# A change to a kernel

A Trainium2 kernel in Tile for eight cores. Each change is traced through the code before it is run; then its result is given, and at the end why.

## The inputs

From the reference program:

~~~python
D_MODEL = 1024
BATCH = 1
SEQ = 256
DEPTH = 1
DEC_BATCH = 1
DEC_SEQ = 2048
PAST_LEN = 256
GRID_W = 64
N_HEADS_A = 8
HEAD_DIM = 64
W_A = N_HEADS_A * HEAD_DIM
W_B = 512
CONV_K = 31
CONV_PAD = CONV_K // 2
WIN_R_MAX = 8
WIN_C = 16
EPS = 1e-6
PROJ_SPLITS = (W_A, 2 * W_A, 3 * W_A, 4 * W_A, 4 * W_A + 2 * W_B, 4 * W_A + 3 * W_B)
D_IN = 4 * W_A + 3 * W_B + 2 * D_MODEL
kernel_name = "gated_natten_conformer_prefix_diffusion"
_drawn_inputs = setup_float32
def setup_float32(seed: int = 0) -> dict:
    key = jax.random.key(0)
    ks = jax.random.split(key, 20)
    n = jax.random.normal
    f32 = jnp.float32
    return {
        "x_prompt": n(ks[0], (BATCH, SEQ, D_MODEL), f32),
        "x_sample": n(ks[1], (DEC_BATCH, DEC_SEQ, D_MODEL), f32),
        "cache_k": n(ks[2], (DEC_BATCH, DEPTH, PAST_LEN, N_HEADS_A, HEAD_DIM), f32),
        "cache_v": n(ks[3], (DEC_BATCH, DEPTH, PAST_LEN, N_HEADS_A, HEAD_DIM), f32),
        "c": n(ks[4], (DEC_BATCH, D_MODEL), f32),
        "c_ctx": n(ks[5], (D_MODEL,), f32),
        "rms_g": 1.0 + 0.1 * n(ks[6], (DEPTH, D_MODEL), f32),
        "w_ada": 0.5 * D_MODEL ** -0.5 * n(ks[7], (DEPTH, D_MODEL, 3 * D_MODEL), f32),
        "b_ada": 0.01 * n(ks[8], (DEPTH, 3 * D_MODEL), f32),
        "w_in": D_MODEL ** -0.5 * n(ks[9], (DEPTH, D_MODEL, D_IN), f32),
        "b_in": 0.01 * n(ks[10], (DEPTH, D_IN), f32),
        "rel_bias": 0.1 * n(ks[11], (DEPTH, N_HEADS_A, 2 * WIN_R_MAX - 1, 2 * WIN_C - 1), f32),
        "dw_w": CONV_K ** -0.5 * n(ks[12], (DEPTH, CONV_K, W_B), f32),
        "dw_b": 0.01 * n(ks[13], (DEPTH, W_B), f32),
        "ln_g": 1.0 + 0.1 * n(ks[14], (DEPTH, W_B), f32),
        "ln_b": 0.01 * n(ks[15], (DEPTH, W_B), f32),
        "w_proj_a": W_A ** -0.5 * n(ks[16], (DEPTH, W_A, D_MODEL), f32),
        "w_proj_b": W_B ** -0.5 * n(ks[17], (DEPTH, W_B, D_MODEL), f32),
        "w_out": D_MODEL ** -0.5 * n(ks[18], (DEPTH, D_MODEL, D_MODEL), f32),
        "final_g": 1.0 + 0.1 * n(ks[19], (D_MODEL,), f32),
    }
def setup_float32(seed=0):
    import zlib
    import numpy as np
    out = dict(_drawn_inputs(seed))
    spreads = {}
    factors = {'cache_k': 8.0,
     'cache_v': 7.398,
     'b_ada': 4.474,
     'b_in': 6.309,
     'rel_bias': 64.0,
     'dw_b': 8.0,
     'ln_g': 7.644,
     'ln_b': 64.0}
    for name, (base, spread) in spreads.items():
        noise = np.random.default_rng([zlib.crc32(name.encode()), seed]).standard_normal(out[name].shape)
        drawn = base * np.exp(spread * noise) if base else spread * noise
        out[name] = __import__('jax').numpy.asarray(drawn.astype(out[name].dtype))
    for name, factor in factors.items():
        out[name] = (out[name] * factor).astype(out[name].dtype)
    return out
def setup_inputs():
    return {k: jnp.asarray(v).astype(jnp.bfloat16) for k, v in setup_float32(0).items()}
~~~

## The kernel

This version passes the check below. Parts that the changes do not touch are left out, as marked.

~~~python
import concourse.bass as bass
import concourse.tile as tile
from concourse import mybir
from concourse.expressions_rust import smax, smin
from concourse.replica_groups import get_cc_xor_peer_info
BF = mybir.dt.bfloat16
F32 = mybir.dt.float32
I32 = mybir.dt.int32
AF = mybir.ActivationFunctionType
OP = mybir.AluOpType
AX = mybir.AxisListType
ALL = ("core_a", "core_b", "hbm")
GROUPS = [list(range(8))]
NEG = -1.0e30
EPS = 1e-6
KW = (0, 8, 24, 32)
def input_shard_spec():
    return {
        "w_ada": (None, None, ALL),
        "b_ada": (None, ALL),
        "rel_bias": (None, ALL, None, None),
        "cache_k": (None, None, None, ALL, None),
        "cache_v": (None, None, None, ALL, None),
    }
def kernel(tc, ins, outs):
    from contextlib import ExitStack
    with ExitStack() as ctx:
        _body(ctx, tc, ins, outs)
def _body(ctx, tc, ins, outs):
    nc = tc.nc
    V, S, P, T = nc.vector, nc.scalar, nc.gpsimd, nc.tensor
    ET = mybir.EngineType
    one = ctx.enter_context(tc.sbuf_pool(name="one", bufs=1))
    wp = ctx.enter_context(tc.sbuf_pool(name="wp", bufs=7))
    wk = ctx.enter_context(tc.sbuf_pool(name="wk", bufs=2))
    ps = ctx.enter_context(tc.psum_pool(name="ps", bufs=2))
    SYNC = mybir.DependencyInfo(mybir.DependencyClass.Sync, mybir.DependencyReason.DATA)
    def after(inst, dep):
        tc.add_manual_dep(inst.ins, dep.ins.name, SYNC, reason="bus order")
    def st(shape, dt, name, tag=None):
        return one.tile(shape, dt, name=name, tag=tag or name)
    def mm_ps(name="mmps"):
        return ps.tile([128, 512], F32, name=name, tag="mm", bufs=2)
    def s_ps(shape, dt, name="sps"):
        return ps.tile(shape, dt, name=name, tag="s", bufs=2)
    def pt_ps(shape, dt, name="ptps"):
        return ps.tile(shape, dt, name=name, tag="pt", bufs=1)
    def o_ps(shape, dt, name="ops"):
        return ps.tile(shape, dt, name=name, tag="o", bufs=1)
# ... lines 50 to 54 left out
    def wchunk(c0, name, dep=None):
        t = wp.tile([128, 8, 512], BF, name=name, tag="w")
        d = nc.sync.dma_start(out=t[:], in_=w_in_v[:, :, c0:c0 + 512])
        if dep is not None:
            after(d, dep)
        return t
    man = tc.manual_schedule()
    man.__enter__()
    modall = st([128, 8, 6], F32, "modall")
    modcc = tc.collective(replica_groups=GROUPS, shared_outs=[modall[:]], sems=1)
    cc = modcc.__enter__()
    rows = st([96, 128], BF, "rows")
    nc.sync.dma_start(out=rows[0:8, :], in_=ins["c"][0].rearrange("(k p) -> k p", p=128))
    nc.sync.dma_start(out=rows[8:16, :], in_=ins["c_ctx"][:].rearrange("(k p) -> k p", p=128))
    wada = st([128, 8, 384], BF, "wada", "tc")
    nc.sync.dma_start(out=wada[:], in_=ins["w_ada"][0].rearrange("(k p) n -> p k n", p=128))
    ident = st([128, 128], BF, "ident")
    V.memset(ident[:], 0.0)
# ... lines 73 to 81 left out
    S.dma_start(out=rows[16:19, :], in_=ins["b_ada"][0].rearrange("(k p) -> k p", p=128))
    S.dma_start(out=rows[19:27, :], in_=ins["rms_g"][0].rearrange("(k p) -> k p", p=128))
    wz = wk.tile([128, 1536], BF, name="wz", tag="sb", bufs=2)
    V.memset(wz[:, 0:640], 0.0)
    VC = st([128, 2, 65], BF, "VC")
# ... lines 87 to 91 left out
    for i in range(2):
        nc.sync.dma_start(out=xs[:, i, :], in_=xs_in[bass.ds(pid * 256 + 128 * i, 128), :])
    w_v = wp.tile([128, 8, 512], BF, name="w_v", tag="w")
    nc.sync.dma_start(out=w_v[:, 0:4, :], in_=w_in_v[:, 0:4, 1024:1536])
    xh = st([128, 1024], BF, "xh", "tx")
    V.memset(xh[32:64, :], 0.0)
# ... lines 98 to 102 left out
    tpad = nc.dram_tensor("tpad", [872], BF)
    nc.sync.dma_start(out=tpad[264:729].unsqueeze(0), in_=ins["rel_bias"][0, 0].rearrange("a b -> (a b)").unsqueeze(0))
    nc.sync.dma_start(out=tpad[0:264].unsqueeze(0), in_=zrow[:, 0:264])
    nc.sync.dma_start(out=tpad[729:872].unsqueeze(0), in_=zrow[:, 0:143])
    L = st([128, 640], BF, "L")
    nh = st([128, 3], F32, "nh")
# ... lines 109 to 123 left out
    S.dma_start(out=rows[27:35, :].rearrange("k (a p) -> k a p", a=2),
                in_=b_in[0:1024].rearrange("(a k p) -> k a p", a=2, p=64))
    S.dma_start(out=rows[35:71, :], in_=b_in[1024:5632].rearrange("(k p) -> k p", p=128))
    S.dma_start(out=rows[71:75, :], in_=ins["dw_b"][0].rearrange("(k p) -> k p", p=128))
    S.dma_start(out=rows[75:79, :], in_=ins["ln_g"][0].rearrange("(k p) -> k p", p=128))
    S.dma_start(out=rows[79:83, :], in_=ins["ln_b"][0].rearrange("(k p) -> k p", p=128))
    hc = st([128, 16], F32, "hc")
    V.tensor_scalar(hc[:], pv[:, 0:16], 0.5, None, OP.mult)
    sc = st([128, 2, 8], BF, "sc")
    V.scalar_tensor_tensor(sc[:].rearrange("p a b -> p (a b)"), th[:], 1.0, hc[:], OP.add, OP.mult)
    vecA = st([128, 27], F32, "vecA")
    pvb = s_ps([128, 128], BF, "pvb")
    T.transpose(pvb[:, 0:27], rows[0:27, :], ident[0:27, 0:27])
    V.tensor_copy(vecA[:], pvb[:, 0:27])
    def heat(n):
        ph = mm_ps("ph")
        for _ in range(n):
            T.matmul(ph[:], lhsT=wz[:, 0:128], rhs=wz[:, 128:640], start=True, stop=True)
    heat(6)
    pmod = pt_ps([128, 3, 2], F32, "pmod")
# ... lines 144 to 148 left out
    i_mod = V.tensor_tensor(modm[:], pmod[:], vecA[:, 16:19].unsqueeze(2).to_broadcast([128, 3, 2]), OP.add)
    inc = cc.remote_dma_broadcast_einops(modall[:], modm[:].rearrange("p a b -> p (a b)"),
                                         remote_sem=cc.sems[0], repeat="R p f -> S p R f")
    cc.wait_inc(cc.sems[0], inc, acquire=[modall[:]])
    modcc.__exit__(None, None, None)
    heat(13)
    after(nc.sync.dma_start(out=w_v[:, 4:8, :], in_=w_in_v[:, 4:8, 1024:1536]), i_mod)
    nc.sync.dma_start(out=L[:], in_=bass.AP(tpad[:].tensor, 0, [[31, 8], [1, 16], [1, 640]]))
    dwv = ins["dw_w"][0]
    nc.sync.dma_start(out=dwr[0:7, :, :], in_=dwv[0:28, :].rearrange("(a s) c -> a s c", s=4))
    nc.sync.dma_start(out=dwr[7:8, 0:3, :], in_=dwv[28:31, :].unsqueeze(0))
    w_q = wchunk(0, "w_q")
    w_k = wchunk(512, "w_k")
    ckt = st([128, 2, 2, 64], BF, "ckt")
    nc.sync.dma_start(out=ckt[:, :, 0, :], in_=ins["cache_k"][0, 0, :, 0, :].rearrange("(a p) d -> p a d", p=128))
    nc.sync.dma_start(out=VC[:, :, 0:64], in_=ins["cache_v"][0, 0, :, 0, :].rearrange("(a p) d -> p a d", p=128))
    def junk_t():
        return wk.tile([128, 1024], BF, name="junk", tag="pr", bufs=2)
# ... lines 167 to 178 left out
    for i in order:
        n = 94 if i == 2 else 128
        V.tensor_scalar(xn[0:n, i, :], xsrc[i], rstd[0:n, i:i + 1], None, OP.mult)
    pxs = [s_ps([128, 4, 512], BF, "px"), s_ps([128, 4, 512], BF, "px"),
           ps.tile([128, 1, 512], BF, name="px", tag="mm", bufs=2)]
    pxk = [(0, 0), (0, 1), (0, 2), (0, 3), (2, 0), (1, 0), (1, 1), (1, 2)]
    korder = (0, 5, 1, 2, 6, 3, 7, 4)
    for i in order:
        for k in korder:
            px, kk = pxs[pxk[k][0]], pxk[k][1]
            ksl = slice(128 * k, 128 * k + 128)
            if i < 2:
                T.transpose(px[:, kk, 62:318].rearrange("p (i r c) -> p r i c", i=2, c=32)[:, 2 * i:2 * i + 2],
                            xn[:, i, ksl], ident[:])
            else:
                T.transpose(px[:, kk, 0:62], xn[0:62, 2, ksl], ident[0:62, 0:62])
                T.transpose(px[:, kk, 318:348], xn[64:94, 2, ksl], ident[64:94, 64:94])
# ... lines 196 to 198 left out
                    pattern=[[0, 8], [-1, 16]], channel_multiplier=1)
    P.affine_select(out=cm[:, 0], in_=cm[:, 0], compare_op=OP.is_ge, fill=NEG, base=8,
                    pattern=[[1, 32]], channel_multiplier=-1)
    P.affine_select(out=cm[:, 0, 16:32], in_=cm[:, 0, 16:32], compare_op=OP.is_ge, fill=NEG, base=7 - 16,
                    pattern=[[-1, 16]], channel_multiplier=1)
    P.affine_select(out=cm[:, 1], in_=cm[:, 1], compare_op=OP.is_ge, fill=NEG, base=0,
                    pattern=[[1, 32]], channel_multiplier=-1)
    P.affine_select(out=cm[:, 1], in_=cm[:, 1], compare_op=OP.is_ge, fill=NEG, base=15,
                    pattern=[[-1, 32]], channel_multiplier=1)
    P.affine_select(out=cm[:, 2, 0:16], in_=cm[:, 2, 0:16], compare_op=OP.is_ge, fill=NEG, base=-8,
                    pattern=[[1, 16]], channel_multiplier=-1)
    P.affine_select(out=cm[:, 2], in_=cm[:, 2], compare_op=OP.is_ge, fill=NEG, base=23,
                    pattern=[[-1, 32]], channel_multiplier=1)
    for rt, lo, n, base, step, cmul in ((0, 0, 16, 15, 16, -1), (0, 0, 16, 112, -16, 1),
                                        (1, 0, 16, 15, 16, -1), (1, 12, 4, 112, -16, 1),
                                        (2, 4, 4, 15 - 64, 16, -1), (2, 0, 16, 176, -16, 1)):
        P.affine_select(out=rm[:, rt, lo:lo + n], in_=rm[:, rt, lo:lo + n], compare_op=OP.is_ge, fill=NEG,
                        base=base + step * lo, pattern=[[step, n]], channel_multiplier=cmul)
    bias = st([128, 3, 3, 768], BF, "bias")
    ones = st([128, 128], BF, "ones")
    P.memset(ones[:], 1.0 / 512)
    I4 = st([128, 32], BF, "I4")
    P.tensor_tensor(I4[:], ident[:, 0:32], ident[:, 32:64], OP.add)
    P.tensor_tensor(I4[:], I4[:], ident[:, 64:96], OP.add)
    P.tensor_tensor(I4[:], I4[:], ident[:, 96:128], OP.add)
    mtab = st([128, 2, 8], F32, "mtab")
    P.memset(mtab[:], 1.0)
    P.memset(mtab[:, 0, 0:1], 0.0)
    P.memset(mtab[:, 1, 7:8], 0.0)
    mk = st([128, 2], F32, "mk")
    P.tensor_copy(mk[:, 0:1], mtab[:, 0, bass.ds(pid, 1)])
    P.tensor_copy(mk[:, 1:2], mtab[:, 1, bass.ds(pid, 1)])
    Lr = L[:]
    def bias_flip(ct, off, D, rts):
        pb = s_ps([128, 512], F32, "pb")
        u0 = off + 1 + 31 * (D + 1)
        view = bass.AP(Lr.tensor, Lr.offset + u0, [list(Lr.ap[0]), [31, 16], [1, 32]])
        T.matmul(pb[:], lhsT=flip[:], rhs=view, start=True, stop=True)
        for rt in rts:
            j0 = 0 if rt == 0 else 4
            dst = bias[:, rt, ct, 32 * j0:512]
            V.tensor_tensor(dst, pb[:, 32 * j0:512], dst, OP.add)
    def mask(ct):
        for rt in range(3):
            j0 = 0 if rt == 0 else 4
            P.tensor_tensor(bias[:, rt, ct, 32 * j0:512].rearrange("p (a b) -> p a b", b=32),
                            rm[:, rt, j0:16].unsqueeze(2).to_broadcast([128, 16 - j0, 32]),
                            cmr[:, ct, :].unsqueeze(1).to_broadcast([128, 16 - j0, 32]), OP.add)
    pcm = o_ps([128, 96], F32, "pcm")
    T.matmul(pcm[:], lhsT=repm[:].rearrange("p a b -> p (a b)"), rhs=cm[:].rearrange("p a b -> p (a b)"),
             start=True, stop=True)
    cmr = st([128, 3, 32], F32, "cmr")
    S.copy(cmr[:].rearrange("p a b -> p (a b)"), pcm[:])
# ... lines 252 to 256 left out
    for k in range(8):
        px, kk = pxs[pxk[k][0]], pxk[k][1]
        if k < 5:
            V.tensor_scalar(hT[:, k, 62:348], px[:, kk, 62:348], s1[:, k, 0:1], mod[:, k, 0:1], OP.mult, OP.add)
            V.tensor_scalar(hT[:, k, 0:62], px[:, kk, 0:62], s1[:, k, 1:2], mod[:, k, 1:2], OP.mult, OP.add)
        else:
            S.activation(hT[:, k, 62:348], px[:, kk, 62:348], AF.Identity, bias=mod[:, k, 0:1], scale=s1[:, k, 0:1])
            S.activation(hT[:, k, 0:62], px[:, kk, 0:62], AF.Identity, bias=mod[:, k, 1:2], scale=s1[:, k, 1:2])
    vecB = st([128, 56], F32, "vecB")
    hvec = st([128, 56], F32, "hvec")
# ... lines 267 to 279 left out
    V.tensor_copy(vecB[:], pv2[:, 27:83])
    V.tensor_scalar(hvec[:], vecB[:], 0.5, None, OP.mult)
    V.tensor_scalar(bqks[:], bqk, qks[:, 0:1], None, OP.mult)
    ghb = st([128, 8, 2], BF, "ghb")
    V.tensor_scalar(ghb[:], mod[:, 16:24, :], 0.5, None, OP.mult)
    man.__exit__(None, None, None)
    man = tc.manual_schedule(engines={ET.PE, ET.SP, ET.Pool})
    man.__enter__()
    RQK = st([128, 8, 288], BF, "RQK")
    RV = st([64, 8, 288], BF, "RV")
    VV = st([64, 8, 288], BF, "VV", "tb")
    QK = st([128, 8, 288], BF, "QK", "ta")
    KC = st([128, 256], BF, "KC")
    w4 = st([128, 128], BF, "w4")
    W4 = st([128, 128, 32], BF, "W4", "tw")
    a2a = tc.collective(replica_groups=GROUPS, shared_outs=[RQK[:], RV[:]], sems=2)
    cc = a2a.__enter__()
    flips = [(ct, off, D, rts) for ct, off in enumerate((15, 7, -1)) for D, rts in ((3, (0, 1)), (-1, (2,)))]
    def natural(dst, src):
        return ((dst[:, 0:256].rearrange("p (r i c) -> p i r c", r=4, i=2),
                 src[:, 32:288].rearrange("p (i r c) -> p i r c", i=2, r=4)),
                (dst[:, 256:288], src[:, 0:32]))
    for m in range(4):
        p = mm_ps()
        for n, k in enumerate(korder):
            T.matmul(p[:, 0:288], lhsT=w_v[:, k, 128 * m:128 * m + 128], rhs=hT[:, k, 30:318],
                     start=(n == 0), stop=(n == 7))
        for e in range(2):
            psl = slice(64 * e, 64 * e + 64)
            for dst, src in natural(VV[:, 2 * m + e, :], p[psl]):
                if m % 2 == 0:
                    i_v = V.tensor_scalar(dst, src, bv[psl, m:m + 1], None, OP.add)
                else:
                    i_v = S.activation(dst, src, AF.Identity, bias=bv[psl, m:m + 1])
    mask(0)
    iv = cc.remote_dma_broadcast_einops(RV[:], VV[:], remote_sem=cc.sems[1], rearrange="R p S f -> S p R f")
    ue = st([128, 4, 352], BF, "ue", "t1c")
    P.memset(ue[:, :, 348:352], 0.0)
    VW = st([128, 34, 65], BF, "VW", "tv")
# ... lines 319 to 330 left out
    P.tensor_copy(dwg[:].rearrange("p g s c -> p s g c"), dwr[:].rearrange("p s (g c) -> p s g c", c=32))
    P.memset(bias[:, :, :, 512:768], 0.0)
    mask(1)
    mask(2)
# ... lines 335 to 337 left out
    for h in range(8):
        p = mm_ps()
        for k in range(8):
            for a, wt in ((0, w_q), (1, w_k)):
                T.matmul(p[64 * a:64 * a + 64, 0:288], lhsT=wt[:, k, 64 * h:64 * h + 64],
                         rhs=hT[:, k, 30:318], start=(k == 0), stop=(k == 7), skip_group_check=True)
        for dst, src in natural(QK[:, h, :], p):
            if h % 2 == 0:
                V.tensor_scalar(dst, src, bqk[:, h:h + 1], qks[:, 0:1], OP.add, OP.mult)
            else:
                i_qk = S.activation(dst, src, AF.Identity, bias=bqks[:, h:h + 1], scale=qks[:, 0:1])
        if h == 4:
            pkc = o_ps([128, 2, 128], BF, "pkc")
# ... lines 351 to 358 left out
        if 2 <= h:
            bias_flip(*flips[h - 2])
    cc.wait_inc(cc.sems[1], iv, acquire=[RV[:]])
    VA = st([64, 34, 128], BF, "VA", "tg")
    VAw = VA[:, 0:32, :].rearrange("p (s w) (r c) -> p w s r c", w=4, c=32)
    for w in range(4):
        eng = V if w % 2 == 0 else P
        eng.tensor_copy(VAw[:, w], RV[:, :, 0:256].rearrange("p s (r c) -> p s r c", c=64)[:, :, :, KW[w]:KW[w] + 32])
    P.tensor_copy(VA[:, 32:34, :].rearrange("p a (s c) -> p (a s) c", c=32), RV[:, :, 256:288])
    iq = cc.remote_dma_broadcast_einops(RQK[:], QK[:], remote_sem=cc.sems[0], rearrange="R p S f -> S p R f")
    cc.wait_inc(cc.sems[0], iq, acquire=[RQK[:]])
    a2a.__exit__(None, None, None)
    Klo = st([64, 8, 288], BF, "Klo", "tc")
    w_za = wchunk(1536, "w_za", i_qk)
# ... lines 373 to 378 left out
    def proj(wt, m, lo, n):
        p = mm_ps()
        for k in range(8):
            T.matmul(p[:, 0:n], lhsT=wt[:, k, 128 * m:128 * m + 128], rhs=hT[:, k, lo:lo + n],
                     start=(k == 0), stop=(k == 7))
        return p
    def glu_b(ct):
        p = proj(w_gb, ct, 0, 348)
        S.activation(tg[:, ct, :], p[:, 0:348], AF.Tanh, bias=hbgb[:, ct:ct + 1], scale=0.5)
    def glu_a(ct):
        p = proj(w_ga, ct, 0, 348)
# ... lines 390 to 407 left out
    def late_loads():
        wg[1] = wchunk(3584 + 512, "w_g1")
        late["wpb"] = wpb = wp.tile([128, 4, 1024], BF, name="wpb", tag="w")
# ... lines 411 to 423 left out
        for i in range(2):
            t = wp.tile([128, 4, 1024], BF, name="wo%d" % i, tag="w")
            nc.sync.dma_start(out=t[:], in_=wo_v[:, 4 * i:4 * i + 4, :])
            wo.append(t)
        late["wpa"] = wpa = wp.tile([128, 4, 1024], BF, name="wpa", tag="w")
# ... lines 429 to 431 left out
    def silu_col(wt, m, bcols, hb, out):
        p = proj(wt, m, 30, 288)
        h = wk.tile([128, 288], BF, name="zh", tag="zh", bufs=2)
        V.tensor_scalar(h[:], p[:, 0:288], bcols[:, m:m + 1], 0.5, OP.add, OP.mult)
        t = wk.tile([128, 288], BF, name="zt", tag="zt", bufs=2)
        S.activation(t[:], h[:], AF.Tanh)
        if out is szb:
            V.scalar_tensor_tensor(out[:, m, :], t[:], 1.0, h[:], OP.add, OP.mult)
        else:
            for e in range(2):
                V.scalar_tensor_tensor(out[:, 2 * m + e, :], t[64 * e:64 * e + 64], 1.0, h[64 * e:64 * e + 64],
                                       OP.add, OP.mult)
# ... lines 444 to 457 left out
    def ln_mean():
        uc = cv["uc"]
        pm = mm_ps()
        for ct in range(4):
            T.matmul(pm[:, 0:288], lhsT=ones[:], rhs=uc[:, ct, :], start=(ct == 0), stop=(ct == 3))
        cv["dc"] = dc = st([128, 4, 288], BF, "dc", "t1b")
        V.tensor_tensor(dc[:], uc[:], pm[:, 0:288].unsqueeze(1).to_broadcast([128, 4, 288]), OP.subtract)
        cv["dq"] = dq = st([128, 4, 288], BF, "dq", "t1c")
        S.activation(dq[:], dc[:], AF.Square)
# ... lines 467 to 471 left out
    def ln_var():
        dq = cv["dq"]
        pvv = mm_ps()
        for i, (lo, hi) in enumerate(toks):
            for ct in range(4):
                T.matmul(pvv[0:hi - lo, i:i + 1], lhsT=dq[:, ct, lo:hi], rhs=ones[:, 0:1], start=(ct == 0),
                         stop=(ct == 3), skip_group_check=True)
        V.tensor_scalar(vs[:, 0:2], pvv[:, 0:2], EPS, None, OP.add)
        V.tensor_scalar(vs[0:32, 2:3], pvv[0:32, 2:3], EPS, None, OP.add)
        P.tensor_tensor(vs[:], vs[:], nh[:], OP.pow)
        P.tensor_copy(vhi[:, 0, :], vs[:])
        P.tensor_tensor(vhi[:, 1, :], vs[:], vhi[:, 0, :], OP.subtract)
# ... lines 484 to 496 left out
    def ln_act():
        vh = cv["vh"]
        cv["tv"] = tv = st([128, 4, 288], BF, "tv", "t1b")
        S.activation(tv[:], vh[:], AF.Tanh)
        V.tensor_tensor(vh[:], vh[:], szb[:], OP.mult)
    def ln_fin():
        V.scalar_tensor_tensor(yb[:], cv["tv"][:], 1.0, cv["vh"][:], OP.add, OP.mult)
    def gate(j):
        if j == 8:
            cv["tgt"] = st([128, 16, 288], BF, "tgt", "tg")
        p = proj(wg[j // 4], j % 4, 30, 288)
        S.activation(cv["tgt"][:, j, :], p[:, 0:288], AF.Tanh, bias=hbg[:, j:j + 1], scale=0.5)
    segs = ((0, 160), (160, 288))
    def proj_b(sg, o0, no):
        if sg == 0 and o0 == 0:
            cv["m2"] = st([128, 8, 288], BF, "m2")
        lo, hi = segs[sg]
        n = hi - lo
        p = mm_ps()
        for i in range(no):
            for k in range(4):
                T.matmul(p[:, n * i:n * i + n], lhsT=late["wpb"][:, k, 128 * (o0 + i):128 * (o0 + i) + 128],
                         rhs=yb[:, k, lo:hi], start=(k == 0), stop=(k == 3))
        V.scalar_tensor_tensor(cv["m2"][:, o0:o0 + no, lo:hi], cv["tgt"][:, 8 + o0:8 + o0 + no, lo:hi], 1.0,
                               p[:, 0:n * no].rearrange("p (a b) -> p a b", b=n), OP.add, OP.mult)
# ... lines 522 to 538 left out
    def scale_wout():
        wos["t"] = t = st([128, 8, 1024], BF, "wos", "tu")
        for k in range(8):
            P.tensor_tensor(t[:, k, :], late["wo"][k // 4][:, k % 4, :], gs[:], OP.mult)
    kvp = st([32, 1024], BF, "kvp")
    def kv_rows():
        psk = pt_ps([32, 512], BF, "psk")
        for h in range(8):
            T.transpose(psk[:, 64 * h:64 * h + 64], QK[64:128, h, 256:288], ident[64:128, 64:128])
        S.copy(kvp[:, 0:512], psk[:])
        psv = o_ps([32, 512], BF, "psv")
        for h in range(8):
            T.transpose(psv[:, 64 * h:64 * h + 64], VV[:, h, 256:288], ident[0:64, 0:64])
        V.tensor_copy(kvp[:, 512:1024], psv[:])
# ... lines 553 to 568 left out
    def fill(n=1):
        for _ in range(n):
            if fillers:
                fillers.pop()[1]()
    QP = st([64, 8, 32], BF, "QP")
    V.tensor_copy(QP[:], RQK[0:64, :, 256:288])
    KP = st([64, 8, 32], BF, "KP")
    V.tensor_copy(KP[:], RQK[64:128, :, 256:288])
    V.tensor_copy(Klo[:, :, 0:256], RQK[64:128, :, 0:256])
    QT = st([128, 4, 256], BF, "QT")
    for w in range(4):
        for half in range(2):
            src = RQK[0:64, 4 * half:4 * half + 4, 0:256].rearrange("p s (r c) -> p s r c", c=64)[:, :, :, 16 * w:16 * w + 16]
            dst = QT[64 * half:64 * half + 64, w, 0:256].rearrange("p (s r c) -> p s r c", s=4, r=4)
            if half == 0:
                P.tensor_copy(dst, src)
            else:
                V.tensor_copy(dst, src)
    P.tensor_tensor(W4[:], I4[:].unsqueeze(1).to_broadcast([128, 128, 32]),
# ... lines 588 to 591 left out
    for q in range(3):
        n = 16 if q < 2 else 2
        pvw = pt_ps([128, 16, 64], BF, "pvw")
        for i in range(n):
            T.transpose(pvw[:, i, :], VA[:, 16 * q + i, :], ident[0:64, 0:64])
        if q == 1:
            S.copy(VW[:, 16 * q:16 * q + n, 0:64], pvw[:, 0:n, :])
        else:
            V.tensor_copy(VW[:, 16 * q:16 * q + n, 0:64], pvw[:, 0:n, :])
        fill(1)
    OT = st([64, 2304], BF, "OT", "ta")
    OTs = [OT[:, 0:1280].rearrange("p (a f) -> p a f", a=8), OT[:, 1280:2304].rearrange("p (a f) -> p a f", a=8)]
    ROs = [st([64, 8, 160], BF, "RO0"), st([64, 8, 128], BF, "RO1")]
    tiles = [("p", 0), ("p", 1)]
    for w in range(4):
        for b0 in range(2):
            tiles += [(b0, w), (b0 + 2, w)]
    state = [None] * len(tiles)
    ons = {}
    def stage_s(pair):
        seqs, post = [], []
        for i in (2 * pair, 2 * pair + 1):
            b, w = tiles[i]
            sp = s_ps([128, 1024], F32, "sp")
            seq = []
            seqs.append(seq)
            if b == "p":
                seq.append((sp[:, 0:256], QP[:].rearrange("p a b -> p (a b)")[:, 128 * w:128 * w + 128],
                            KP[:].rearrange("p a b -> p (a b)")))
                post.append((i, sp, None))
                continue
            half = b // 2
            psl = slice(64 * half, 64 * half + 64)
            lhs = QT[psl, w, 128 * (b % 2):128 * (b % 2) + 128]
            kt = Klo[:] if half == 0 else RQK[64:128]
            if b == 0:
                s0, nb, c0 = 0, 3, 128
            elif b == 3:
                s0, nb, c0 = 5, 3, 128
            else:
                s0, nb, c0 = 2 * b - 1, 4, 0
            for j in range(nb):
                seq.append((sp[:, c0 + 128 * j:c0 + 128 * j + 128], lhs,
                            kt[:, s0 + j, 0:256].rearrange("p (r c) -> p r c", c=64)[:, :, KW[w]:KW[w] + 32]))
            seq.append((sp[:, 512:768], lhs, KC[psl, :]))
            post.append((i, sp, (s0, nb, c0)))
        for j in range(5):
            for seq in seqs:
                if j < len(seq):
                    T.matmul(seq[j][0], lhsT=seq[j][1], rhs=seq[j][2], start=True, stop=True)
        for i, sp, geo in post:
            b, w = tiles[i]
            pr = wk.tile([128, 768], BF, name="pr", tag="pr", bufs=2)
            nm = wk.tile([128, 1], F32, name="nm", tag="nm", bufs=3)
            if geo is None:
                V.tensor_reduce(nm[:], sp[:, 0:256], AX.X, OP.max, negate=True)
                S.activation(pr[:, 0:256], sp[:, 0:256], AF.Exp, bias=nm[:], scale=1.0)
                state[i] = (pr, [VW[:, 32, :], VW[:, 33, :]])
                continue
            s0, nb, c0 = geo
            rt = 1 if b == 0 else (2 if b == 3 else 0)
            cty = (0, 1, 1, 2)[w]
            sb = wk.tile([128, 768], F32, name="sb", tag="sb", bufs=2)
            V.tensor_tensor_reduce(sb[:, c0:768], sp[:, c0:768], bias[:, rt, cty, c0:768], -1.0, 3.0e38,
                                   OP.add, OP.min, nm[:])
            S.activation(pr[:, 0:768 - c0], sb[:, c0:768], AF.Exp, bias=nm[:], scale=-1.0)
            state[i] = (pr, [VW[:, 4 * (s0 + j) + w, :] for j in range(nb)] + [VC[:, 0, :], VC[:, 1, :]])
    def stage_t(i):
        pr, vb = state[i]
        nb = len(vb)
        ptp = pt_ps([128, 768], BF, "ptp") if i % 2 == 0 else ps.tile([128, 768], BF, name="ptp", tag="mm", bufs=2)
        for j in range(nb):
            T.transpose(ptp[:, 128 * j:128 * j + 128], pr[:, 128 * j:128 * j + 128], ident[:])
        pT = wk.tile([128, 768], BF, name="pT", tag="pT", bufs=2)
        if i % 2:
            V.tensor_copy(pT[:, 0:128 * nb], ptp[:, 0:128 * nb])
        else:
            S.copy(pT[:, 0:128 * nb], ptp[:, 0:128 * nb])
        state[i] = (pT, vb)
    pos = {}
    def stage_v(i):
        pT, vb = state[i]
        nb = len(vb)
        if i % 2 == 0:
            pos[i // 2] = ps.tile([128, 2, 128], F32, name="po", tag="o", bufs=1)
# ... lines 677 to 679 left out
        if i % 2:
            rc = wk.tile([128, 2], F32, name="rc", tag="rc", bufs=3)
            V.reciprocal(rc[:], po[:, :, 64])
            on = ons[i // 2] = wk.tile([128, 2, 64], BF, name="on", tag="on", bufs=2)
            V.tensor_tensor(on[:], po[:, :, 0:64], rc[:].unsqueeze(2).to_broadcast([128, 2, 64]), OP.mult)
    def stage_o(i):
        on = ons[i // 2]
        pot = ps.tile([128, 128], BF, name="pot", tag="o", bufs=1)
        T.transpose(pot[:], on[:].rearrange("p a b -> p (a b)"), ident[:])
        for e in range(2):
            b, w = tiles[i - 1 + e]
            src = pot[64 * e:64 * e + 64, :]
            if b == "p":
                src = src.rearrange("p (a b) -> p a b", a=4)
                dst = OTs[0][:, 4 * w:4 * w + 4, 0:32]
            else:
                src = src.rearrange("p (s r c) -> p s r c", s=2, r=4)
                o0 = 0 if w // 2 else 32
                dst = OTs[w // 2][:, 2 * b:2 * b + 2, o0:o0 + 128]
                dst = dst.rearrange("p s (r c) -> p s r c", c=32)[:, :, :, 16 * (w % 2):16 * (w % 2) + 16]
            S.copy(dst, src)
    n_p = len(tiles) // 2
    n_h = 4
    ya = st([128, 4, 288], BF, "ya", "szb")
    sze = sza[:].rearrange("p (m e) f -> p m e f", e=2)
    def gated(sg):
        lo, hi = segs[sg]
        ROe = ROs[sg][:].rearrange("p (m e) f -> p m e f", e=2)
        for e in range(2):
            V.tensor_tensor(ya[64 * e:64 * e + 64, :, lo:hi], ROe[:, :, e, :], sze[:, :, e, lo:hi], OP.mult)
    def proj_a(sg, o0, no):
        if sg == 0 and o0 == 0:
            cv["mT"] = st([128, 8, 288], BF, "mT", "tw")
        lo, hi = segs[sg]
        n = hi - lo
        p = mm_ps()
        for i in range(no):
            for k in range(4):
                T.matmul(p[:, n * i:n * i + n], lhsT=late["wpa"][:, k, 128 * (o0 + i):128 * (o0 + i) + 128],
                         rhs=ya[:, k, lo:hi], start=(k == 0), stop=(k == 3))
        m1 = wk.tile([128, 512], BF, name="m1", tag="m1", bufs=2)
        m1v = m1[:, 0:n * no].rearrange("p (a b) -> p a b", b=n)
        V.scalar_tensor_tensor(m1v, cv["tgt"][:, o0:o0 + no, lo:hi], 1.0,
                               p[:, 0:n * no].rearrange("p (a b) -> p a b", b=n), OP.add, OP.mult)
        V.tensor_tensor(cv["mT"][:, o0:o0 + no, lo:hi], m1v, cv["m2"][:, o0:o0 + no, lo:hi], OP.add)
    yp = st([128, 256], BF, "yp")
    acc = {}
    def res_in(c, pz):
        acc[c] = pz
        sel = identP[:, c // 2, :]
        for j in range(2):
            T.matmul(pz[64 * j:64 * j + 64, :], lhsT=sel, rhs=xs[:, c % 2, 512 * j:512 * j + 512],
                     start=True, stop=False, skip_group_check=True)
    def chunk_mm(c, ks):
        pz = acc[c]
        for k in ks:
            for j in range(2):
                T.matmul(pz[64 * j:64 * j + 64, :], lhsT=cv["mT"][:, k, 32 + 64 * c:96 + 64 * c],
                         rhs=wos["t"][:, k, 512 * j:512 * j + 512], start=False, stop=(k == 7), skip_group_check=True)
    def chunk_sq(c):
        s2 = acc["s", c] = wk.tile([128, 1], F32, name="s2", tag="s2", bufs=2)
        S.activation(junk_t()[:, 0:512], acc[c][:], AF.Square, accum_out=s2[:])
    def chunk_norm(c):
        psr = mm_ps("psr")
        T.matmul(psr[:, 0:1], lhsT=B2[:].rearrange("p a b -> p (a b)"), rhs=acc["s", c][:], start=True, stop=True)
        acc["r", c] = r2 = wk.tile([128, 1], F32, name="r2", tag="r2", bufs=2)
        V.tensor_scalar(r2[:], psr[:, 0:1], 1.0 / 1024, EPS, OP.mult, OP.add)
        P.tensor_tensor(r2[:], r2[:], nh[:, 0:1], OP.pow)
    def chunk_out(c):
        if c == 0:
            acc["ys"] = st([128, 4, 512], BF, "ys", "tb")
        acc["y", c] = acc["ys"][:, c, :]
        V.scalar_tensor_tensor(acc["y", c], acc[c][:], acc["r", c][:], late["fg"][:], OP.mult, OP.mult)
    def prompt_mm():
        pp = mm_ps()
        for k in range(8):
            for j in range(4):
                T.matmul(pp[32 * j:32 * j + 32, 0:256], lhsT=cv["mT"][:, k, 0:32],
                         rhs=late["wo"][k // 4][:, k % 4, 256 * j:256 * j + 256],
                         start=(k == 0), stop=(k == 7), skip_group_check=True)
        acc["p"] = pp
    def prompt_norm():
        pp = acc["p"]
        zp = acc["zp"] = st([128, 256], F32, "zp")
        V.tensor_tensor(zp[:], pp[:, 0:256], gp[:], OP.mult)
        V.tensor_tensor(zp[:], zp[:], late["xp2"][:], OP.add)
        ssp = st([128, 1], F32, "ssp")
        S.activation(junk_t()[:, 0:256], zp[:], AF.Square, accum_out=ssp[:])
        acc["ssp"] = ssp
    def prompt_rms():
        ssp = acc["ssp"]
        psp = mm_ps("psp")
        T.matmul(psp[:, 0:1], lhsT=B4[:].rearrange("p a b -> p (a b)"), rhs=ssp[:], start=True, stop=True)
        msp = st([128, 1], F32, "msp")
        V.tensor_scalar(msp[:], psp[:, 0:1], 1.0 / 1024, EPS, OP.mult, OP.add)
        rsp = st([128, 1], F32, "rsp")
        P.tensor_tensor(rsp[:], msp[:], nh[:, 0:1], OP.pow)
        acc["rsp"] = rsp
    def prompt_out():
        zp, rsp = acc["zp"], acc["rsp"]
        V.scalar_tensor_tensor(yp[:], zp[:], rsp[:], late["fgp"][:], OP.mult, OP.mult)
    def gather(cc, sends, first=False):
        for arm in tc.SwitchCoreId([ET.Pool]):
            r = arm.logical % 8
            if r:
                peer = get_cc_xor_peer_info(arm.logical, r, node_id_4=arm.node_id_4)
                for sem, dst, src, buf in sends:
                    cc.remote_dma(dst(r), src, remote_sem=cc.sems[sem], pid=peer.peer_pid,
                                  routing_id=peer.peer_routing_id, dma_engine_mask=peer.peer_dma_mask)
            else:
                if first:
                    cc.wait_entry_barrier(synchronizes=[sends[0][3]])
                inc = sum(bin(get_cc_xor_peer_info(arm.logical + q, q, node_id_4=arm.node_id_4).peer_dma_mask).count("1")
                          for q in range(1, 8))
                for sem, dst, src, buf in sends:
                    cc.wait_inc(cc.sems[sem], inc, acquire=[buf])
    def send_chunk(cc, c, ey, sems, first=False):
        y = acc["y", c]
        gather(cc, [(sems[j], lambda r, j=j: ey[64 * j:64 * j + 64, r, :], y[64 * j:64 * j + 64, :],
                     ey[64 * j:64 * j + 64]) for j in range(2)], first)
    spid = nc.sync.partition_id()
    apid = nc.partition_id([ET.SP, ET.Activation])
    def put_kv():
        with tc.If(spid == 0):
            for t, o in ((0, outs[2]), (1, outs[3])):
                ov = o[0, 0].rearrange("(b q) h d -> q b (h d)", q=128)
                fsl = slice(512 * t, 512 * t + 512)
                nc.sync.dma_start(out=ov[0:32, 0, :], in_=kvp[:, fsl])
                nc.sync.dma_start(out=ov[32:128, 0, :], in_=kvl[32:128, 0, fsl])
                nc.sync.dma_start(out=ov[:, 1, :], in_=kvl[:, 1, fsl])
    def put_prompt():
        with tc.If(spid == 0):
            nc.sync.dma_start(out=outs[0][0, 0:32, :].rearrange("p (j f) -> j p f", j=4), in_=yp[:])
            for j in range(4):
                fsl = slice(256 * j, 256 * j + 256)
                nc.sync.dma_start(out=outs[0][0, 32:256, fsl].rearrange("(r p) f -> p r f", p=32),
                                  in_=eyp[32 * j:32 * j + 32, 1:8, :])
    outv = outs[1][0].rearrange("(r h a i t) f -> i h a t r f", h=2, a=2, i=2, t=32)
    def put_own(c):
        with tc.If((spid if c < 2 else apid) == 0):
            for j in range(2):
                psl, fsl = slice(64 * j, 64 * j + 64), slice(512 * j, 512 * j + 512)
                (nc.sync if c < 2 else nc.scalar).dma_start(out=outv[c // 2, c % 2, :, :, 0, fsl], in_=acc["y", c][psl, :])
    def put_chunk(c, ey):
        with tc.If(spid == 0):
            for j in range(2):
                psl, fsl = slice(64 * j, 64 * j + 64), slice(512 * j, 512 * j + 512)
                for a in range(2):
                    nc.sync.dma_start(out=outv[c // 2, c % 2, a, :, 1:8, fsl],
                                      in_=ey[64 * j + 32 * a:64 * j + 32 * a + 32, 1:8, :])
    stage_s(0)
    fill(2)
    def pair(q, f):
        a, b = 2 * q, 2 * q + 1
        stage_t(a)
        f[0]()
        if q:
            stage_o(a - 1)
            if q - 1 == n_h:
                send_ro(0)
        stage_t(b)
        f[4]()
        if q + 1 < n_p:
            stage_s(q + 1)
        f[1]()
        stage_v(a)
        stage_v(b)
        f[2]()
        f[3]()
    def nop():
        pass
    def send_ro(i):
        if i == 0:
            blk = tc.collective(replica_groups=GROUPS, shared_outs=[ROs[0][:]], sems=1)
            c = blk.__enter__()
            n = c.remote_dma_broadcast_einops(ROs[0][:], OTs[0], remote_sem=c.sems[0], rearrange="R p S f -> S p R f")
            c.wait_inc(c.sems[0], n, acquire=[ROs[0][:]])
            blk.__exit__(None, None, None)
    for q in range(n_h + 1):
        left = 4 * (n_h + 1 - q)
        def f(left=left):
            goal = sum(w for w, _ in fillers) / state_left["n"]
            state_left["n"] -= 1
            got = 0
            while fillers and got + fillers[-1][0] / 2 <= goal:
                got += fillers[-1][0]
                fill()
        if q == 0:
            state_left = {"n": left}
        pair(q, [f] * 4 + [nop])
    fill(99)
    pb0 = [lambda o=o: proj_b(0, o[0], o[1]) for o in ((0, 3), (3, 3), (6, 2))]
    pa0 = [lambda o=o: proj_a(0, o[0], o[1]) for o in ((0, 3), (3, 3), (6, 2))]
    def more(n):
        def f():
            for _ in range(n):
                later.pop()()
        return f
    pair(5, [more(2), more(2), pb0[0], pb0[1], nop])
    pb0[2]()
    lnd = wp.tile([128, 2, 2048], BF, name="lnd", tag="w")
    kvl = lnd[:, 0, :].rearrange("p (a f) -> p a f", a=2)
    eyp = lnd[:, 1, :].rearrange("p (a f) -> p a f", a=8)
    ey0 = wp.tile([128, 8, 512], BF, name="ey0", tag="w")
    ey1 = wp.tile([128, 8, 512], BF, name="ey1", tag="w")
    blkB = tc.collective(replica_groups=GROUPS, shared_outs=[ROs[1][:], lnd[:], ey0[:], ey1[:]], sems=7)
    cB = blkB.__enter__()
    gather(cB, [(1, lambda r: kvl[32 * (r % 4):32 * (r % 4) + 32, r // 4, :], kvp[:], kvl)], True)
    put_kv()
    gated(0)
    pair(6, [more(2), more(2), nop, nop, nop])
    pa0[0]()
    pa0[1]()
    def chunk(c):
        res_in(c, s_ps([128, 512], F32, "pz"))
        chunk_mm(c, range(8))
        chunk_sq(c)
    def c0o():
        chunk_out(0)
        gather(cB, [(2, lambda r: ey0[:, r, :], acc["y", 0], ey0[:])])
        put_chunk(0, ey0)
    pair(7, [nop, lambda: proj_b(1, 0, 4), lambda: proj_b(1, 4, 4), nop, nop])
    stage_t(2 * n_p - 2)
    pa0[2]()
    stage_o(2 * n_p - 3)
    stage_t(2 * n_p - 1)
    res_in(0, s_ps([128, 512], F32, "pz"))
    stage_v(2 * n_p - 2)
    stage_v(2 * n_p - 1)
    man.__exit__(None, None, None)
    man = tc.manual_schedule()
    man.__enter__()
    prompt_mm()
    stage_o(2 * n_p - 1)
    n1 = cB.remote_dma_broadcast_einops(ROs[1][:], OTs[1], remote_sem=cB.sems[0], rearrange="R p S f -> S p R f")
    cB.wait_inc(cB.sems[0], n1, acquire=[ROs[1][:]])
    prompt_norm()
    chunk_mm(0, range(4))
    prompt_rms()
    prompt_out()
    gather(cB, [(3, lambda r: eyp[:, r, :], yp[:], eyp)])
    put_prompt()
    chunk_mm(0, range(4, 8))
    chunk_sq(0)
    res_in(1, s_ps([128, 512], F32, "pz"))
    chunk_mm(1, range(4))
    chunk_norm(0)
    chunk_out(0)
    send_chunk(cB, 0, ey0, (2, 5))
    put_own(0)
    put_chunk(0, ey0)
    gated(1)
    chunk_mm(1, range(4, 8))
    chunk_sq(1)
    res_in(2, pt_ps([128, 512], F32, "pz"))
    proj_a(1, 0, 4)
    chunk_norm(1)
    chunk_out(1)
    send_chunk(cB, 1, ey1, (4, 6))
    put_own(1)
    put_chunk(1, ey1)
    blkB.__exit__(None, None, None)
    proj_a(1, 4, 4)
    res_in(3, o_ps([128, 512], F32, "pz"))
    ey2 = wp.tile([128, 8, 512], BF, name="ey2", tag="w")
    ey3 = wp.tile([128, 8, 512], BF, name="ey3", tag="w")
    with tc.collective(replica_groups=GROUPS, shared_outs=[ey2[:], ey3[:]], sems=4) as cC:
        chunk_mm(2, range(8))
        chunk_sq(2)
        chunk_mm(3, range(4))
        for c, ey in ((2, ey2), (3, ey3)):
            chunk_norm(c)
            chunk_out(c)
            send_chunk(cC, c, ey, (2 * c - 4, 2 * c - 3), c == 2)
            if c == 2:
                chunk_mm(3, range(4, 8))
                chunk_sq(3)
            put_own(c)
            put_chunk(c, ey)
    man.__exit__(None, None, None)
~~~

## The check

Each version is built for the chip and then run in the instruction-level simulator with its race detector on. The run must end, and the outputs must be finite and agree with the reference within bounds. A version can fail by a data race, a semaphore race, a deadlock, NaN or inf, wrong values, a read of memory that it has not written, or a refusal by the build. The simulator fills memory that was never written with NaN and refuses most reads of bytes that still belong to an earlier tile. Tile gives a tile its slot at its first write; tiles of one tag take their slots in the order in which the code first writes them, while other ready work may be reordered; a deadlock over slots is found when the kernel is built.

## Change 1, to the kernel above

~~~diff
--- before.py
+++ after.py
@@ -214,7 +214,7 @@
                                         (2, 4, 4, 15 - 64, 16, -1), (2, 0, 16, 176, -16, 1)):
         P.affine_select(out=rm[:, rt, lo:lo + n], in_=rm[:, rt, lo:lo + n], compare_op=OP.is_ge, fill=NEG,
                         base=base + step * lo, pattern=[[step, n]], channel_multiplier=cmul)
-    bias = st([128, 3, 3, 768], BF, "bias")
+    bias = st([128, 3, 3, 768], BF, "bias", "bias")
     ones = st([128, 128], BF, "ones")
     P.memset(ones[:], 1.0 / 512)
     I4 = st([128, 32], BF, "I4")
@@ -740,7 +740,7 @@
         s2 = acc["s", c] = wk.tile([128, 1], F32, name="s2", tag="s2", bufs=2)
         S.activation(junk_t()[:, 0:512], acc[c][:], AF.Square, accum_out=s2[:])
     def chunk_norm(c):
-        psr = mm_ps("psr")
+        psr = mm_ps("psr") if c == 0 else s_ps([128, 512], F32, "psr")
         T.matmul(psr[:, 0:1], lhsT=B2[:].rearrange("p a b -> p (a b)"), rhs=acc["s", c][:], start=True, stop=True)
         acc["r", c] = r2 = wk.tile([128, 1], F32, name="r2", tag="r2", bufs=2)
         V.tensor_scalar(r2[:], psr[:, 0:1], 1.0 / 1024, EPS, OP.mult, OP.add)
@@ -778,25 +778,31 @@
     def prompt_out():
         zp, rsp = acc["zp"], acc["rsp"]
         V.scalar_tensor_tensor(yp[:], zp[:], rsp[:], late["fgp"][:], OP.mult, OP.mult)
-    def gather(cc, sends, first=False):
+    sent = {}
+    def gather(cc, sends, local=None, last=None):
         for arm in tc.SwitchCoreId([ET.Pool]):
             r = arm.logical % 8
             if r:
                 peer = get_cc_xor_peer_info(arm.logical, r, node_id_4=arm.node_id_4)
                 for sem, dst, src, buf in sends:
                     cc.remote_dma(dst(r), src, remote_sem=cc.sems[sem], pid=peer.peer_pid,
+                                  local_sem=None if local is None else cc.sems[local],
                                   routing_id=peer.peer_routing_id, dma_engine_mask=peer.peer_dma_mask)
+                if local is not None:
+                    n = bin(peer.peer_dma_mask).count("1") * len(sends)
+                    key = (arm.node_id_4, arm.logical)
+                    sent[key] = sent.get(key, 0) + n
+                if last:
+                    cc.wait_inc(cc.sems[local], sent[key], acquire_for_writing=last, block_collective=True)
             else:
-                if first:
-                    cc.wait_entry_barrier(synchronizes=[sends[0][3]])
                 inc = sum(bin(get_cc_xor_peer_info(arm.logical + q, q, node_id_4=arm.node_id_4).peer_dma_mask).count("1")
                           for q in range(1, 8))
                 for sem, dst, src, buf in sends:
                     cc.wait_inc(cc.sems[sem], inc, acquire=[buf])
-    def send_chunk(cc, c, ey, sems, first=False):
-        y = acc["y", c]
-        gather(cc, [(sems[j], lambda r, j=j: ey[64 * j:64 * j + 64, r, :], y[64 * j:64 * j + 64, :],
-                     ey[64 * j:64 * j + 64]) for j in range(2)], first)
+    def send_chunk(c):
+        y, ey = acc["y", c], eys[c]
+        gather(cB, [(3 + 2 * c + j, lambda r, j=j: ey[64 * j:64 * j + 64, r, :], y[64 * j:64 * j + 64, :],
+                     ey[64 * j:64 * j + 64]) for j in range(2)], local=2, last=[acc["ys"][:], yp[:]] if c == 3 else None)
     spid = nc.sync.partition_id()
     apid = nc.partition_id([ET.SP, ET.Activation])
     def put_kv():
@@ -805,8 +811,8 @@
                 ov = o[0, 0].rearrange("(b q) h d -> q b (h d)", q=128)
                 fsl = slice(512 * t, 512 * t + 512)
                 nc.sync.dma_start(out=ov[0:32, 0, :], in_=kvp[:, fsl])
-                nc.sync.dma_start(out=ov[32:128, 0, :], in_=kvl[32:128, 0, fsl])
-                nc.sync.dma_start(out=ov[:, 1, :], in_=kvl[:, 1, fsl])
+                nc.sync.dma_start(out=ov[32:128, 0, :], in_=lnds["kv"][32:128, 0, fsl])
+                nc.sync.dma_start(out=ov[:, 1, :], in_=lnds["kv"][:, 1, fsl])
     def put_prompt():
         with tc.If(spid == 0):
             nc.sync.dma_start(out=outs[0][0, 0:32, :].rearrange("p (j f) -> j p f", j=4), in_=yp[:])
@@ -820,7 +826,8 @@
             for j in range(2):
                 psl, fsl = slice(64 * j, 64 * j + 64), slice(512 * j, 512 * j + 512)
                 (nc.sync if c < 2 else nc.scalar).dma_start(out=outv[c // 2, c % 2, :, :, 0, fsl], in_=acc["y", c][psl, :])
-    def put_chunk(c, ey):
+    def put_chunk(c):
+        ey = eys[c]
         with tc.If(spid == 0):
             for j in range(2):
                 psl, fsl = slice(64 * j, 64 * j + 64), slice(512 * j, 512 * j + 512)
@@ -848,13 +855,17 @@
         f[3]()
     def nop():
         pass
+    lnds = {}
     def send_ro(i):
-        if i == 0:
-            blk = tc.collective(replica_groups=GROUPS, shared_outs=[ROs[0][:]], sems=1)
-            c = blk.__enter__()
-            n = c.remote_dma_broadcast_einops(ROs[0][:], OTs[0], remote_sem=c.sems[0], rearrange="R p S f -> S p R f")
-            c.wait_inc(c.sems[0], n, acquire=[ROs[0][:]])
-            blk.__exit__(None, None, None)
+        lnds["t"] = lnd = wp.tile([128, 2, 2048], BF, name="lnd", tag="w")
+        lnds["kv"] = kvl = lnd[:, 0, :].rearrange("p (a f) -> p a f", a=2)
+        blk = tc.collective(replica_groups=GROUPS, shared_outs=[ROs[0][:], lnd[:]], sems=2)
+        c = blk.__enter__()
+        n = c.remote_dma_broadcast_einops(ROs[0][:], OTs[0], remote_sem=c.sems[0], rearrange="R p S f -> S p R f")
+        c.wait_inc(c.sems[0], n, acquire=[ROs[0][:]])
+        gather(c, [(1, lambda r: kvl[32 * (r % 4):32 * (r % 4) + 32, r // 4, :], kvp[:], kvl)])
+        put_kv()
+        blk.__exit__(None, None, None)
     for q in range(n_h + 1):
         left = 4 * (n_h + 1 - q)
         def f(left=left):
@@ -877,29 +888,18 @@
         return f
     pair(5, [more(2), more(2), pb0[0], pb0[1], nop])
     pb0[2]()
-    lnd = wp.tile([128, 2, 2048], BF, name="lnd", tag="w")
-    kvl = lnd[:, 0, :].rearrange("p (a f) -> p a f", a=2)
-    eyp = lnd[:, 1, :].rearrange("p (a f) -> p a f", a=8)
-    ey0 = wp.tile([128, 8, 512], BF, name="ey0", tag="w")
-    ey1 = wp.tile([128, 8, 512], BF, name="ey1", tag="w")
-    blkB = tc.collective(replica_groups=GROUPS, shared_outs=[ROs[1][:], lnd[:], ey0[:], ey1[:]], sems=7)
-    cB = blkB.__enter__()
-    gather(cB, [(1, lambda r: kvl[32 * (r % 4):32 * (r % 4) + 32, r // 4, :], kvp[:], kvl)], True)
-    put_kv()
     gated(0)
     pair(6, [more(2), more(2), nop, nop, nop])
     pa0[0]()
     pa0[1]()
-    def chunk(c):
-        res_in(c, s_ps([128, 512], F32, "pz"))
-        chunk_mm(c, range(8))
-        chunk_sq(c)
-    def c0o():
-        chunk_out(0)
-        gather(cB, [(2, lambda r: ey0[:, r, :], acc["y", 0], ey0[:])])
-        put_chunk(0, ey0)
     pair(7, [nop, lambda: proj_b(1, 0, 4), lambda: proj_b(1, 4, 4), nop, nop])
     stage_t(2 * n_p - 2)
+    lnd = lnds["t"]
+    eyp = lnd[:, 1, :].rearrange("p (a f) -> p a f", a=8)
+    eys = [wp.tile([128, 8, 512], BF, name="ey%d" % c, tag="w") for c in range(3)]
+    eys.append(st([128, 8, 512], BF, "ey3", "bias"))
+    blkB = tc.collective(replica_groups=GROUPS, shared_outs=[ROs[1][:], lnd[:]] + [e[:] for e in eys], sems=11)
+    cB = blkB.__enter__()
     pa0[2]()
     stage_o(2 * n_p - 3)
     stage_t(2 * n_p - 1)
@@ -914,46 +914,44 @@
     n1 = cB.remote_dma_broadcast_einops(ROs[1][:], OTs[1], remote_sem=cB.sems[0], rearrange="R p S f -> S p R f")
     cB.wait_inc(cB.sems[0], n1, acquire=[ROs[1][:]])
     prompt_norm()
-    chunk_mm(0, range(4))
+    chunk_mm(0, range(6))
     prompt_rms()
     prompt_out()
-    gather(cB, [(3, lambda r: eyp[:, r, :], yp[:], eyp)])
+    gather(cB, [(1, lambda r: eyp[:, r, :], yp[:], eyp)], local=2)
     put_prompt()
-    chunk_mm(0, range(4, 8))
+    chunk_mm(0, range(6, 8))
     chunk_sq(0)
     res_in(1, s_ps([128, 512], F32, "pz"))
     chunk_mm(1, range(4))
+    gated(1)
     chunk_norm(0)
     chunk_out(0)
-    send_chunk(cB, 0, ey0, (2, 5))
+    send_chunk(0)
     put_own(0)
-    put_chunk(0, ey0)
-    gated(1)
+    put_chunk(0)
     chunk_mm(1, range(4, 8))
     chunk_sq(1)
     res_in(2, pt_ps([128, 512], F32, "pz"))
     proj_a(1, 0, 4)
     chunk_norm(1)
     chunk_out(1)
-    send_chunk(cB, 1, ey1, (4, 6))
+    send_chunk(1)
     put_own(1)
-    put_chunk(1, ey1)
-    blkB.__exit__(None, None, None)
+    put_chunk(1)
     proj_a(1, 4, 4)
     res_in(3, o_ps([128, 512], F32, "pz"))
-    ey2 = wp.tile([128, 8, 512], BF, name="ey2", tag="w")
-    ey3 = wp.tile([128, 8, 512], BF, name="ey3", tag="w")
-    with tc.collective(replica_groups=GROUPS, shared_outs=[ey2[:], ey3[:]], sems=4) as cC:
+    if True:
         chunk_mm(2, range(8))
         chunk_sq(2)
         chunk_mm(3, range(4))
-        for c, ey in ((2, ey2), (3, ey3)):
+        for c in (2, 3):
             chunk_norm(c)
             chunk_out(c)
-            send_chunk(cC, c, ey, (2 * c - 4, 2 * c - 3), c == 2)
+            send_chunk(c)
             if c == 2:
                 chunk_mm(3, range(4, 8))
                 chunk_sq(3)
             put_own(c)
-            put_chunk(c, ey)
+            put_chunk(c)
+    blkB.__exit__(None, None, None)
     man.__exit__(None, None, None)
~~~

### Trace

1. The diff, in order.
   - `bias` gets an explicit tag "bias".
   - `chunk_norm` takes `psr` from PSUM tag "mm" for c=0 and from tag "s" for c=1..3.
   - `gather` loses `first` and its `wait_entry_barrier`. It gains `local`, `last`, the dict `sent`, and a wait in the sending arms.
   - `send_chunk(c)` uses `eys[c]`, `cB`, sems 3+2c+j, and local sem 2.
   - `put_kv` reads `lnds["kv"]`; `put_chunk(c)` reads `eys[c]`.
   - `send_ro` allocates `lnd` (tag "w"), opens a block with 2 sems, and does the kv gather and `put_kv`.
   - The old block opening after pair 5 goes, with unused `chunk` and `c0o`.
   - `blkB` opens after `stage_t(16)` with `ROs[1]`, `lnd`, ey0..ey2 (tag "w"), ey3 (tag "bias") and 11 sems.
   - `chunk_mm(0)` is split 6+2, `gated(1)` moves up, block cC goes, and `blkB` closes last.

2. Names. `tiles` has 2 + 4*2*2 = 18 entries, so `n_p` = 9. `send_ro(0)` runs where `q - 1 == n_h`, that is q=5, once. `lnds` is filled there, before `put_kv` and before `lnd = lnds["t"]`. `eyp`, `eys` and `cB` are bound before `put_prompt` and the first `send_chunk`. No remaining call uses `kvl` from the outer scope.

3. Is `kvp` written before the earlier kv gather? The call of `kv_rows` is in left-out lines. It reads `QK`, whose tag is "ta" with one buffer, and `OT` takes that tag. `OT` is first written in `stage_o(1)`, inside pair 1, so the `QK` reader must precede it. `kvp` is thus filled well before pair 5. Receivers: r=1..3 give rows 32..127 of a=0, r=4..7 give rows 0..127 of a=1, and `put_kv` reads exactly those.

4. Entry barrier. Formerly core 0 only received in the first operation of a block, hence the explicit barrier. In `send_ro` the first operation is now the `ROs[0]` broadcast, which every core issues; core 0 then waits for peers' data. In `blkB` the first is the `ROs[1]` broadcast, again on all cores. The gathers follow it. The same broadcast-first form opened the a2a block and the old RO block with no explicit barrier, both carrying their shared buffers. `lnd` is in the shared outs of both new blocks, so a peer's write to `kvl` or `eyp` follows core 0's entry.

5. Slots of tag "w", seven. At `send_ro`, known live tiles are wpb, wo0, wo1 and wpa. `proj_b(0,...)` in pair 5 needs gates 8 and up, and `gate` allocates `tgt` at j=8, so g2 and g3 come first. If gates 0..7 are the remaining eight `later` items, wg0 and wg1 are live: six, with `lnd` seven. `later` is not printed. A later release would be by PE work that reads weights; that work does not read `lnd`.

6. At `blkB`, wpb's last readers are `proj_b(1,0,4)` and `proj_b(1,4,4)` in pair 7, before the opening. Live then: wo0, wo1, wpa, lnd, plus ey0, ey1, ey2. That is 7 of 7. wpa is read until `proj_a(1,4,4)` and wo until `prompt_mm`; neither is asked to leave. The former ey3, an eighth, is what the "bias" tag holds.

7. ey3 over bias. The slot is 3*3*768*2 = 13824 bytes, ey3 is 8*512*2 = 8192, so nothing grows. The last `bias` read is VectorE's `tensor_tensor_reduce` in `stage_s(8)`, issued by pair 7. Could a peer write ey3 while core 0 still reads bias? ey3 is a shared out of `blkB`, so core 0's readiness includes release of bias, and peers' sends follow the block's entry. VectorE reaches that read without any `blkB` data. Neither race nor cycle.

8. Receive sems. 0: RO, 1: eyp, 2: local. Chunk 0: 3,4; chunk 1: 5,6; chunk 2: 7,8; chunk 3: 9,10. The top index 10 is below 11, and no receive sem is used twice. In `send_ro`, 0 and 1 of 2. Each received sem has one DMA from each of seven peers, and the wait is the sum of their masks' bit counts.

9. Local sem. On a sender with mask popcount m: prompt adds m, each chunk 2m. `sent` runs m, 3m, 5m, 7m, 9m, and the wait at c=3 is for 9m. The Trainium skill warns that DMAs sharing a semaphore make partial counts ambiguous; here only the full total is waited for, so no subset meets it. The key is (node_id_4, logical), the same values that select the peer, so arms keep separate sums. The kv gather has `local=None` and belongs to another block. Core 0 sends nothing in gathers and has no such wait. `key` is defined whenever `last` is, since `last` always comes with `local=2`.

10. Source lifetime. `ys` and `yp` are not rewritten after their sends; each chunk writes its own `ys[:, c, :]`. The final acquire covers both. `put_own(3)` only reads `ys`, after it in program order.

11. PSUM. Tags: s 2x2 banks, mm 2, pt 1, o 1 = 8 banks, unchanged. Tag "s" order: pz0, pz1, psr1, psr2, psr3. psr1 needs pz0 free; its readers `chunk_sq(0)` and `chunk_out(0)` stand before `chunk_norm(1)`. psr2 can use psr1's slot, read by one `tensor_scalar`, or pz1's after `chunk_out(1)`. psr3 likewise. pz2 is in pt and pz3 in o. Mm order pp, psp, psr0, proj_a: pp is read in `prompt_norm`, earlier than psr0's write.

12. Moved work. PE at psr1 waits on `chunk_out(0)`, which needs psr0, `pow` on Pool and VectorE; all precede. On core 0 Pool waits for peers' chunk 0 before `pow` of chunk 1, while peers' sends wait on nothing of core 0 past entry but its `ROs[1]` broadcast, which it issues before the gathers. `gated(1)` now precedes `chunk_norm(0)` but follows the `ROs[1]` acquire, and still precedes `proj_a(1,0,4)`. `chunk_mm(0)` covers k 0..5 then 6,7, with stop at 7 and start false onto `res_in`, so the sum is the same.

13. lnd across blocks. `put_kv` reads `lnd[:,0]` on SP while later peers write `lnd[:,1]`: disjoint bytes, and entry orders them besides. `eyp[...,1:8,:]` is filled by r=1..7 before `put_prompt`.

14. Weighing. No certain fault appears. The riskiest new access is the remote write of ey3 into bias's slot, closed by its place in `shared_outs` of `blkB`, opened after `stage_s(8)`. What stays open is the exact 7 of 7 in tag "w" and the final local wait inside the switch, where a failure would be a hang. The forecast is a pass.

Verdict before the run: it passes the check (chance of passing: 77 in 100).

### Result

The version passed the check.

## Why change 1 passed

A near version deadlocked:

~~~text
concourse.bass_interp.DeadlockException: Deadlock detected!
 Core 3 deadlocked waiting for Sem104 (collective_3_88), sem=16 is_ge 96 in instruction I-23222
 Core 3 deadlocked waiting for Sem97 (barrier_Pool_Activation_PE_DVE_SP_release), sem=0 is_ge 1 in instruction I-18112
~~~

From that version to this one:

~~~diff
--- before.py
+++ after.py
@@ -791,7 +791,8 @@
                 if local is not None:
                     n = bin(peer.peer_dma_mask).count("1") * len(sends)
-                    sent[r] = sent.get(r, 0) + n
+                    key = (arm.node_id_4, arm.logical)
+                    sent[key] = sent.get(key, 0) + n
                 if last:
-                    cc.wait_inc(cc.sems[local], sent[r], acquire_for_writing=last, block_collective=True)
+                    cc.wait_inc(cc.sems[local], sent[key], acquire_for_writing=last, block_collective=True)
             else:
                 inc = sum(bin(get_cc_xor_peer_info(arm.logical + q, q, node_id_4=arm.node_id_4).peer_dma_mask).count("1")
~~~

The riskiest line is the new send-completion wait: `cc.wait_inc(cc.sems[local], sent[key], acquire_for_writing=last, block_collective=True)`. With `block_collective=True` it really executes on Pool, so a count too high hangs the core. What keeps it right is `key = (arm.node_id_4, arm.logical)`. The Python loop over `tc.SwitchCoreId` builds every arm, but a core runs one, so a sum must collect only that arm's sends. Here each key gains one prompt send and eight chunk sends: 9m, with m that peer mask's bit count.

The near version used `sent[r]` with `r = arm.logical % 8`. Arms that share r but differ in `node_id_4` or `logical` added to one entry, so the awaited total included sends this core never issues. Its message shows core 3 waiting with `sem=16 is_ge 96`; which wait this is stays unexplained. The second line, the barrier release at 0, is likely the rest of core 3 held behind Pool. The number of arms per r is not printed, and 16 is not a multiple of 9, so the exact make-up of 16 and 96 stays unexplained. The deciding rule, that a blocking wait on the `local_sem` of its sends must equal this arm's own increments, comes from the code and the settled fact on `block_collective`.

On a chip. No chip run of this version is shown, and a pass in the simulator leaves that open.

The trace in hindsight. The forecast was right. Step 9 decided it: per-arm keys give m, 3m, 5m, 7m, 9m, and the recount agrees. Step 12 is false in "On core 0 Pool waits for peers' chunk 0 before `pow` of chunk 1": that `cc.wait_inc` has no `block_collective`, so it executes nothing and holds later reads of the `ey0` halves. Step 4 makes the same slip in "core 0 then waits for peers' data": the wait after the `ROs[0]` broadcast executes nothing and holds later accesses to `ROs[0]`. In step 8 the last sentence fits the gather semaphores, not semaphore 0: the RO broadcast is pushed by all eight cores, each adding 2, 16 in all. The other numbers hold: 18 tiles, 13824 and 8192 bytes, top semaphore index 10 of 11, 8 banks. Step 3 rests on the left-out call of `kv_rows`, step 5 on the unprinted order of `later` and the gate weights. The pass settles, for build and simulator, both doubts of step 14: seven slots of tag "w" suffice and the local wait is met.

To carry over. When a Python counter feeds a blocking wait on the `local_sem` of sends inside switch arms, check that its key separates every arm that is built, and that the total equals the increments one core's own sends really cause.
